# A change to a kernel

A Trainium2 kernel in raw Bass for eight cores. Each change is traced through the code before it is run; then its result is given, and at the end why.

## The inputs

From the reference program:

~~~python
D_MODEL = 1024
BATCH = 4
SEQ = 8192
DEPTH = 1
D_FF = 2816
D_CONV = D_MODEL // 2
D_POOL = D_MODEL - D_CONV
CONV_WIDTH = 31
POOL_WINDOWS = (2, 4, 8, 16)
N_POOL_GROUPS = len(POOL_WINDOWS)
POOL_GROUP = D_POOL // N_POOL_GROUPS
D_IN = 2 * D_CONV + D_POOL
RMS_EPS = 1e-6
LN_EPS = 1e-5
FFN_RES_WEIGHT = 0.5
def setup_inputs(seed: int = 0) -> dict:
    key = jax.random.key(seed)
    ks = jax.random.split(key, 24)
    f32 = jnp.float32
    def nrm(k, shape, fan_in):
        return jax.random.normal(k, shape, f32) * (fan_in ** -0.5)
    def gain(k, n):
        return 1.0 + 0.02 * jax.random.normal(k, (n,), f32)
    def bias(k, n):
        return 0.02 * jax.random.normal(k, (n,), f32)
    return {
        "x": jax.random.normal(ks[0], (BATCH, SEQ, D_MODEL), f32),
        "ffn1_norm": gain(ks[1], D_MODEL),
        "ffn1_w_gate": nrm(ks[2], (D_MODEL, D_FF), D_MODEL),
        "ffn1_w_up": nrm(ks[3], (D_MODEL, D_FF), D_MODEL),
        "ffn1_w_down": nrm(ks[4], (D_FF, D_MODEL), D_FF),
        "mix_norm": gain(ks[5], D_MODEL),
        "w_in": nrm(ks[6], (D_MODEL, D_IN), D_MODEL),
        "conv_dw": nrm(ks[7], (CONV_WIDTH, D_CONV), CONV_WIDTH),
        "conv_dw_b": bias(ks[8], D_CONV),
        "conv_ln_g": gain(ks[9], D_CONV),
        "conv_ln_b": bias(ks[10], D_CONV),
        "conv_pw": nrm(ks[11], (D_CONV, D_CONV), D_CONV),
        "pool_w": nrm(ks[12], (N_POOL_GROUPS, POOL_GROUP, POOL_GROUP), POOL_GROUP),
        "pool_scale": gain(ks[13], D_POOL),
        "w_out": nrm(ks[14], (D_CONV + D_POOL, D_MODEL), D_CONV + D_POOL),
        "ffn2_norm": gain(ks[15], D_MODEL),
        "ffn2_w_gate": nrm(ks[16], (D_MODEL, D_FF), D_MODEL),
        "ffn2_w_up": nrm(ks[17], (D_MODEL, D_FF), D_MODEL),
        "ffn2_w_down": nrm(ks[18], (D_FF, D_MODEL), D_FF),
        "final_norm": gain(ks[19], D_MODEL),
    }
~~~

## The kernel

This version passes the check below. Parts that the changes do not touch are left out, as marked.

~~~python
import numpy as np
import concourse.bass as bass
import concourse.mybir as mybir
from concourse.bass_utils import run_bass_kernel_spmd
F32 = mybir.dt.float32
BF16 = mybir.dt.bfloat16
AF = mybir.ActivationFunctionType
ALU = mybir.AluOpType
D_MODEL = 1024
D_FF = 2816
D_CONV = 512
CONV_W = 31
KC = 8
FCH = 11
CC = 4
HALO = 32
SUBW = 512
TT = 1024
NSLOT = 6
NBANK = 8
NBF = 4
NTMP = 3
NDG = 3
RMS_EPS = 1e-6
LN_EPS = 1e-5
V_FFN1, V_MIX, V_FFN2, V_FIN = 0, 8, 16, 24
V_NORM = (V_FFN1, V_MIX, V_FFN2, V_FIN)
V_CB, V_LNG, V_LNB, V_PSC = 32, 36, 40, 44
V_DW = 48
NV = V_DW + CC * CONV_W
A, B, H = 0, 1, 2
SUB_N = (SUBW, SUBW, HALO)
SUB_SL = (slice(HALO, HALO + SUBW), slice(HALO + SUBW, HALO + TT), slice(0, HALO))
GROUPS = ((0, 4), (4, 4), (8, 3))
class Once:
    def __init__(self, eng):
        self.eng, self.got = eng, {}
    def wait_ge(self, s, v):
        if self.got.get(s.name, 0) < v:
            self.got[s.name] = v
            self.eng.wait_ge(s, v)
def schedule(nt):
    out = []
    pending = []
    def flush():
        out.extend(pending)
        pending.clear()
    def ffn(j, f, subs):
        for s in subs:
            for fc in range(8):
                out.append(("up", j, f, s, fc))
                if s != H and fc == 5:
                    flush()
        for s in subs:
            for fc in range(8, 11):
                out.append(("up", j, f, s, fc))
        for dg in range(2):
            for s in subs:
                for dl in range(4):
                    out.append(("down", j, f, s, 0, dg * 4 + dl))
        for g0, nf in GROUPS:
            for s in subs:
                for fi in range(nf):
                    out.append(("up", j, f, s, FCH + g0 + fi))
        for s in subs:
            for dg in range(2):
                for dl in range(4):
                    out.append(("down", j, f, s, 1, dg * 4 + dl))
                if dg == 0 and s != H:
                    flush()
            if f == 0:
                pending.append(("norm", j, 1, s))
            else:
                out.append(("norm", j, 3, s))
                out.append(("out", j, s))
                if j + 1 < nt:
                    out.append(("load", j + 1, s))
                    pending.append(("norm", j + 1, 0, s))
    for j in range(nt):
        subs = (H, A, B) if j == 0 else (A, B)
        if j == 0:
            for s in subs:
                out.append(("load", 0, s))
            for s in subs:
                out.append(("norm", 0, 0, s))
        ffn(j, 0, subs)
        for s in subs:
            for c in range(CC):
                out.append(("ag", j, s, c))
                if s == A and c == 1:
                    flush()
            for c in range(CC):
                out.append(("p", j, s, c))
            if s == A:
                out.append(("hist", j, A))
        for c in range(CC):
            out.append(("conv", j, A, c))
# ... lines 98 to 109 left out
        for dc in range(KC):
# ... lines 111 to 113 left out
            out.append(("pw", j, B, c))
        for g in range(CC):
            out.append(("pool", j, B, g))
        out.append(("norm", j, 2, A))
        for dc in range(KC):
            out.append(("wo", j, B, dc))
        pending.append(("norm", j, 2, B))
        ffn(j, 1, (A, B))
    flush()
    return out
def bank_table(steps):
    tab = {}
    turns = [0] * NBANK
    held = set()
    at = 0
    def give(lab, hold=False):
        nonlocal at
        while at in held:
            at = (at + 1) % NBANK
        tab[lab] = (at, turns[at])
        turns[at] += 1
        if hold:
            held.add(at)
        at = (at + 1) % NBANK
    for st in steps:
        kind = st[0]
        if kind == "up":
            give(("gate",) + st[1:])
            give(("upm",) + st[1:])
        elif kind == "ag":
            give(("a",) + st[1:])
            give(("g",) + st[1:])
        elif kind == "conv":
            give(st, hold=True)
        elif kind == "evac":
            give(("s1",) + st[1:], hold=True)
            give(("s2",) + st[1:], hold=True)
            for c in range(CC):
                held.discard(tab[("conv",) + st[1:] + (c,)][0])
        elif kind == "ln":
            held.discard(tab[("s1",) + st[1:]][0])
            held.discard(tab[("s2",) + st[1:]][0])
        elif kind in ("norm", "down", "p", "pw", "pool", "wo"):
            give(st)
    return tab
def weight_order(nt):
    out = []
    for j in range(nt):
        for f in (0, 1):
            nm = ("ffn1", "ffn2")[f]
            for half in range(2):
                for g, (g0, nf) in enumerate(GROUPS):
                    fc = half * FCH + g0
                    end = fc + nf - 1
                    out.append((("g", j, f, half, g), nm + "_g", 0, 8, fc * 128, nf * 128, ("gate", j, f, B, end)))
                    out.append((("u", j, f, half, g), nm + "_u", 0, 8, fc * 128, nf * 128, ("upm", j, f, B, end)))
                for dg in range(2):
                    for q, (k0, nk) in enumerate(((0, 8), (8, 3))):
                        out.append((("d", j, f, half, dg, q), nm + "_d", (half * FCH + k0) * 128, nk, dg * 512, 512,
                                    ("down", j, f, B, half, dg * 4 + 3)))
            if f == 0:
                out.append((("wa", j), "w_in", 0, 8, 0, 512, ("a", j, B, 3)))
                out.append((("wg", j), "w_in", 0, 8, 512, 512, ("g", j, B, 3)))
                out.append((("wp", j), "w_in", 0, 8, 1024, 512, ("p", j, B, 3)))
                out.append((("pw", j), "conv_pw", 0, 4, 0, 512, ("pw", j, B, 3)))
                out.append((("pl", j), "pool_w", 0, 4, 0, 128, ("pool", j, B, 3)))
                out.append((("wo", j, 0), "w_out", 0, 8, 0, 512, ("wo", j, B, 3)))
                out.append((("wo", j, 1), "w_out", 0, 8, 512, 512, ("wo", j, B, 7)))
    return out
def build_program(nt=4):
    TOK = nt * TT
    nc = bass.Bass("TRN2", target_bir_lowering=False)
    def din(name, shape):
        return nc.dram_tensor(name, list(shape), F32, kind="ExternalInput").ap()
    xT_d = din("xT", [D_MODEL, HALO + TOK])
    pos_d = din("pos", [128, 16])
    vecs_d = din("vecs", [128, NV])
    ident_d = din("ident", [128, 128])
    W = {}
# ... lines 193 to 197 left out
    W["conv_pw"] = din("conv_pw", [D_CONV, D_CONV])
    W["pool_w"] = din("pool_w", [4 * 128, 128])
    W["w_out"] = din("w_out", [D_MODEL, D_MODEL])
    outT_d = nc.dram_tensor("outT", [D_MODEL, TOK], F32, kind="ExternalOutput").ap()
    WCOLS = HALO + TT
    sb = nc.alloc_sbuf_tensor
    xT = sb("xT_sb", [128, KC, WCOLS], F32)
    hT = sb("hT_sb", [128, KC, WCOLS], BF16)
    actT = sb("actT_sb", [128, FCH, WCOLS], BF16)
    wring = [sb(f"wr{i}", [128, 8, 512], BF16) for i in range(NSLOT)]
    bfr = [sb(f"bfr{i}", [128, SUBW], BF16) for i in range(NBF)]
    tmpf = [sb(f"tmpf{i}", [128, SUBW], F32) for i in range(NTMP)]
    stt = [sb(f"stt{i}", [128, SUBW], F32) for i in range(2)]
    lnM = sb("lnM", [128, SUBW], F32)
    lnV = sb("lnV", [128, SUBW], F32)
    ubuf = [sb(f"ubuf{i}", [128, CC, HALO + SUBW], BF16) for i in range(2)]
    pbuf = [sb(f"pbuf{i}", [128, CC, 16 + SUBW], F32) for i in range(2)]
    psc = [sb(f"psc{i}", [128, 16 + SUBW], F32) for i in range(2)]
    convo = sb("convo", [128, CC, SUBW], F32)
    yb = sb("yb", [128, CC, SUBW], BF16)
    mixed = [sb(f"mixed{i}", [128, SUBW], BF16) for i in range(2)]
    catT = sb("catT", [128, 2 * CC, SUBW], BF16)
    dgr = [sb(f"dgr{i}", [128, 8, 128], BF16) for i in range(NDG)]
    dgp = [sb(f"dgp{i}", [128, 8, 128], BF16) for i in range(NDG)]
    vecs = sb("vecs_sb", [128, NV], F32)
    wh = sb("wh_sb", [128, CC * CONV_W], F32)
    ones = sb("ones_sb", [128, 128], BF16)
    ident = sb("ident_sb", [128, 128], BF16)
    identf = sb("identf_sb", [128, 128], F32)
# ... lines 227 to 229 left out
    fix = sb("fix_sb", [128, 16], F32)
    bank = [nc.alloc_psum_tensor(f"bank{i}", [128, SUBW], F32) for i in range(NBANK)]
    sem = nc.alloc_semaphore
    bank_full = [sem(f"bank_full{i}") for i in range(NBANK)]
    bank_free = [sem(f"bank_free{i}") for i in range(NBANK)]
    w_full = [sem(f"w_full{i}") for i in range(NSLOT)]
    x_in = [[sem(f"x_in{s}_{c}") for c in range(KC)] for s in range(3)]
    x_out = [[sem(f"x_out{s}_{c}") for c in range(KC)] for s in range(2)]
    c_vecs, c_pos, c_ident = sem("c_vecs"), sem("c_pos"), sem("c_ident")
    const_ready = sem("const_ready")
    sq_done = sem("sq_done")
    sq_used = sem("sq_used")
    rstd_done = sem("rstd_done")
    h_done = sem("h_done")
# ... lines 244 to 256 left out
    BANK = bank_table(steps)
    worder = weight_order(nt)
    WN = {w[0]: n for n, w in enumerate(worder)}
    norms = [st for st in steps if st[0] == "norm"]
    NORM = {st: i for i, st in enumerate(norms)}
    SQ = {}
# ... lines 263 to 267 left out
    SQ_USED = {}
# ... lines 269 to 280 left out
    TMP = {}
# ... lines 282 to 288 left out
    HN = {st: i for i, st in enumerate(st for st in norms if st[2] < 3)}
    FIN = {(st[1], st[3]): i for i, st in enumerate(st for st in norms if st[2] == 3)}
    LN = {(st[1], st[2]): i for i, st in enumerate(st for st in steps if st[0] == "ln")}
    HIST = {(st[1], st[2]): i for i, st in enumerate(st for st in steps if st[0] == "hist")}
    def full_of(lab):
        b, u = BANK[lab]
        return bank_full[b], u + 1
    def free_of(lab):
        b, u = BANK[lab]
        return bank_free[b], u + 1
    def tmp_free(k):
        lab = tmp_labels[k - NTMP]
        if lab[0] == "up":
            return free_of(("upm",) + lab[1:])
        if lab[0] == "ag":
            return free_of(("a",) + lab[1:])
        return y_done, LN[(lab[1], lab[2])] * CC + lab[3] + 1
    def h_label(j, n, s):
        return ("norm", j, n, s)
    def x_done(j, n, s, c):
        if n == 0:
            return x_in[s][c], 16 * (j + 1)
        if n == 1:
            return free_of(("down", j, 0, s, 1, c))
        if n == 2:
            return free_of(("wo", j, s, c))
        return free_of(("down", j, 1, s, 1, c))
    def pe_program(t):
        need = Once(t)
        def open_bank(lab):
            b, u = BANK[lab]
            if u:
                need.wait_ge(bank_free[b], u)
            return bank[b], bank_full[b]
        def weights(key):
            n = WN[key]
            need.wait_ge(w_full[n % NSLOT], 16 * (n // NSLOT + 1))
            return wring[n % NSLOT]
        need.wait_ge(const_ready, 4)
        dg_n = [0, 0]
        for st in steps:
            kind, j = st[0], st[1]
            if kind == "norm":
                n = SUB_N[st[3]]
                ps, full = open_bank(st)
                for c in range(KC):
                    q = SQ[st + (c,)]
                    need.wait_ge(sq_done, q + 1)
                    ins = t.matmul(ps[:, 0:n], lhsT=ones[:], rhs=bfr[q % NBF][:, 0:n], start=(c == 0), stop=(c == 7))
                    if c < 7:
# ... lines 339 to 341 left out
            elif kind == "up":
                _, _, f, s, fc = st
                n, sl = SUB_N[s], SUB_SL[s]
                half, r = divmod(fc, FCH)
                g, fi = divmod(r, 4)
                for nm, key in (("gate", "g"), ("upm", "u")):
                    w = weights((key, j, f, half, g))
                    ps, full = open_bank((nm,) + st[1:])
                    need.wait_ge(h_done, KC * (HN[h_label(j, 2 * f, s)] + 1))
                    for k in range(KC):
                        ins = t.matmul(ps[:, 0:n], lhsT=w[:, k, fi * 128:(fi + 1) * 128], rhs=hT[:, k, sl],
                                       start=(k == 0), stop=(k == KC - 1))
                    ins.then_inc(full, 1)
            elif kind == "down":
# ... lines 356 to 360 left out
                ps, full = open_bank(st)
                need.wait_ge(*free_of(("upm", j, f, s, half * FCH + FCH - 1)))
                for fl in range(FCH):
                    w = w0 if fl < 8 else w1
# ... lines 365 to 367 left out
            elif kind == "ag":
                _, _, s, c = st
                n, sl = SUB_N[s], SUB_SL[s]
                for nm, key in (("a", "wa"), ("g", "wg")):
                    w = weights((key, j))
                    ps, full = open_bank((nm,) + st[1:])
                    need.wait_ge(h_done, KC * (HN[h_label(j, 1, s)] + 1))
                    for k in range(KC):
                        ins = t.matmul(ps[:, 0:n], lhsT=w[:, k, c * 128:(c + 1) * 128], rhs=hT[:, k, sl],
# ... lines 377 to 412 left out
            elif kind == "evac":
                p1, full1 = open_bank(("s1",) + st[1:])
                p2, full2 = open_bank(("s2",) + st[1:])
                for c in range(2 * CC):
                    q = SQ[st + (c,)]
                    ps, full = (p1, full1) if c % 2 == 0 else (p2, full2)
                    need.wait_ge(sq_done, q + 1)
                    ins = t.matmul(ps[:], lhsT=ones[:], rhs=bfr[q % NBF][:], start=(c < 2), stop=(c >= 6))
                    if c < 6:
# ... lines 422 to 453 left out
    def act_program(a):
        need = Once(a)
        need.wait_ge(const_ready, 4)
        need.wait_ge(c_vecs, 16)
        for st in steps:
            kind, j = st[0], st[1]
            if kind == "norm":
                _, _, nn, s = st
                n, sl, i = SUB_N[s], SUB_SL[s], NORM[st]
                for c in range(KC):
                    q = SQ[st + (c,)]
                    need.wait_ge(*x_done(j, nn, s, c))
                    if q >= NBF:
                        need.wait_ge(*SQ_USED[q - NBF])
                    a.activation(out=bfr[q % NBF][:, 0:n], in_=xT[:, c, sl], func=AF.Square).then_inc(sq_done, 1)
                need.wait_ge(*full_of(st))
                if i >= 2:
                    old = norms[i - 2]
                    if old[2] < 3:
                        need.wait_ge(h_done, KC * (HN[old] + 1))
                    else:
                        need.wait_ge(fin_done, KC * (FIN[(old[1], old[3])] + 1))
                b = BANK[st][0]
                r = stt[i % 2]
                a.activation(out=r[:, 0:n], in_=bank[b][:, 0:n], func=AF.Ln, scale=1.0 / D_MODEL,
                             bias=epsc[:, 0:1]).then_inc(bank_free[b], 1)
                need.wait_ge(*free_of(st))
                a.activation(out=r[:, 0:n], in_=r[:, 0:n], func=AF.Exp, scale=-0.5).then_inc(rstd_done, 1)
            elif kind == "up":
                n, k = SUB_N[st[3]], TMP[st]
                lab = ("gate",) + st[1:]
                b = BANK[lab][0]
                need.wait_ge(*full_of(lab))
                if k >= NTMP:
                    need.wait_ge(*tmp_free(k))
                a.activation(out=tmpf[k % NTMP][:, 0:n], in_=bank[b][:, 0:n], func=AF.Silu).then_inc(bank_free[b], 1)
            elif kind == "ag":
                n, k = SUB_N[st[2]], TMP[st]
                lab = ("g",) + st[1:]
                b = BANK[lab][0]
                need.wait_ge(*full_of(lab))
                need.wait_ge(*tmp_free(k))
                a.activation(out=tmpf[k % NTMP][:, 0:n], in_=bank[b][:, 0:n], func=AF.Tanh,
                             scale=0.5).then_inc(bank_free[b], 1)
            elif kind == "p":
                _, _, s, c = st
                b = BANK[st][0]
                need.wait_ge(*full_of(st))
                if s == H:
                    a.activation(out=pbuf[0][:, c, 0:16], in_=bank[b][:, 16:32],
                                 func=AF.Identity).then_inc(bank_free[b], 1)
                else:
                    if j > 0:
                        need.wait_ge(mixed_done, (2 * (j - 1) + s + 1) * CC)
                        need.wait_ge(hist_done, 2 * (HIST[(j - 1, s)] + 1))
                    a.activation(out=pbuf[s][:, c, 16:16 + SUBW], in_=bank[b][:],
                                 func=AF.Identity).then_inc(bank_free[b], 1)
            elif kind == "evac":
                s = st[2]
                e = LN[(j, s)]
                for c in range(CC):
                    lab = ("conv", j, s, c)
                    b = BANK[lab][0]
                    need.wait_ge(*full_of(lab))
                    if e > 0:
                        need.wait_ge(ln_t, 2 * CC * e)
                    a.activation(out=convo[:, c, :], in_=bank[b][:], func=AF.Identity,
                                 bias=vecs[:, V_CB + c:V_CB + c + 1]).then_inc(bank_free[b], 1)
                    need.wait_ge(*free_of(lab))
                    q = SQ[st + (2 * c,)]
                    need.wait_ge(*SQ_USED[q - NBF])
                    a.activation(out=bfr[q % NBF][:], in_=convo[:, c, :], func=AF.Copy).then_inc(sq_done, 1)
                    need.wait_ge(*SQ_USED[q + 1 - NBF])
                    a.activation(out=bfr[(q + 1) % NBF][:], in_=convo[:, c, :], func=AF.Square).then_inc(sq_done, 1)
            elif kind == "ln":
                s = st[2]
                e = LN[(j, s)]
                need.wait_ge(*free_of(("s2", j, s)))
                a.activation(out=lnV[:], in_=lnV[:], func=AF.Ln, bias=epsc[:, 1:2]).then_inc(lnv_done, 1)
                need.wait_ge(lnv_done, 2 * e + 1)
                a.activation(out=lnV[:], in_=lnV[:], func=AF.Exp, scale=-0.5).then_inc(lnv_done, 1)
                for c in range(CC):
# ... lines 536 to 539 left out
                    a.activation(out=yb[:, c, :], in_=tmpf[k % NTMP][:], func=AF.Silu,
                                 scale=vecs[:, V_LNG + c:V_LNG + c + 1],
                                 bias=vecs[:, V_LNB + c:V_LNB + c + 1]).then_inc(y_done, 1)
            elif kind == "pw":
                _, _, s, co = st
                b = BANK[st][0]
                need.wait_ge(*full_of(st))
                if (j, s) != (0, A):
                    need.wait_ge(*full_of(("wo", j if s == B else j - 1, A if s == B else B, KC - 1)))
                a.activation(out=catT[:, co, :], in_=bank[b][:], func=AF.Copy).then_inc(bank_free[b], 1)
            elif kind == "pool":
                _, _, s, g = st
                b = BANK[st][0]
                need.wait_ge(*full_of(st))
                a.activation(out=catT[:, CC + g, :], in_=bank[b][:], func=AF.Identity,
                             scale=vecs[:, V_PSC + g:V_PSC + g + 1]).then_inc(bank_free[b], 1)
    def dve_program(v):
        need = Once(v)
# ... lines 558 to 563 left out
        for i in range(2):
            v.memset(psc[i][:], 0.0).then_inc(tree, 1)
            n_tree[0] += 1
        need.wait_ge(c_ident, 16)
        v.tensor_copy(out=ident[:], in_=identf[:]).then_inc(const_ready, 1)
        need.wait_ge(c_vecs, 16)
        v.tensor_scalar(out=wh[:], in0=vecs[:, V_DW:V_DW + CC * CONV_W], scalar1=0.5, scalar2=None,
# ... lines 571 to 577 left out
        need.wait_ge(const_ready, 10)
        def diag(c):
            for j0 in range(0, CONV_W, 8):
                nj = min(8, CONV_W - j0)
                k = dg_n[0]
                dg_n[0] += 1
                if k >= NDG:
                    need.wait_ge(*DG_USED[0][k - NDG])
                wsl = wh[:, c * CONV_W + j0:c * CONV_W + j0 + nj]
                v.tensor_tensor(out=dgr[k % NDG][:, 0:nj, :], in0=ident[:].unsqueeze(1).to_broadcast([128, nj, 128]),
                                in1=wsl.unsqueeze(2).to_broadcast([128, nj, 128]),
                                op=ALU.mult).then_inc(dg_done[0], 1)
        for st in steps:
            kind, j = st[0], st[1]
            if kind == "norm" and st[2] < 3:
# ... lines 593 to 595 left out
                if nn == 0 and j > 0:
                    need.wait_ge(*full_of(("upm", j - 1, 1, s, 2 * FCH - 1)))
                elif nn == 1:
                    need.wait_ge(*full_of(("upm", j, 0, s, 2 * FCH - 1)))
                elif nn == 2:
                    need.wait_ge(*full_of(("p", j, s, CC - 1)))
                for c in range(KC):
                    need.wait_ge(*x_done(j, nn, s, c))
                    col = V_NORM[nn] + c
                    v.scalar_tensor_tensor(out=hT[:, c, sl], in0=xT[:, c, sl], scalar=vecs[:, col:col + 1],
                                           in1=stt[i % 2][:, 0:n], op0=ALU.mult, op1=ALU.mult).then_inc(h_done, 1)
            elif kind == "up":
                _, _, f, s, fc = st
                n, sl, k = SUB_N[s], SUB_SL[s], TMP[st]
                half, fl = divmod(fc, FCH)
                lab = ("upm",) + st[1:]
                b = BANK[lab][0]
                need.wait_ge(*full_of(lab))
                need.wait_ge(*free_of(("gate",) + st[1:]))
                if half == 1:
                    need.wait_ge(*full_of(("down", j, f, s, 0, KC - 1)))
                elif f == 1:
                    need.wait_ge(*full_of(("down", j, 0, s, 1, KC - 1)))
                elif j > 0:
                    need.wait_ge(*full_of(("down", j - 1, 1, s, 1, KC - 1)))
                v.tensor_tensor(out=actT[:, fl, sl], in0=bank[b][:, 0:n], in1=tmpf[k % NTMP][:, 0:n],
                                op=ALU.mult).then_inc(bank_free[b], 1)
            elif kind == "down":
                _, _, f, s, half, dc = st
                n, sl = SUB_N[s], SUB_SL[s]
                b = BANK[st][0]
                need.wait_ge(*full_of(st))
                if half == 1:
                    need.wait_ge(*free_of(("down", j, f, s, 0, dc)))
                elif f == 1:
                    need.wait_ge(*free_of(("wo", j, s, dc)))
                v.scalar_tensor_tensor(out=xT[:, dc, sl], in0=bank[b][:, 0:n], scalar=0.5, in1=xT[:, dc, sl],
                                       op0=ALU.mult, op1=ALU.add).then_inc(bank_free[b], 1)
            elif kind == "ag":
                _, _, s, c = st
                n, k = SUB_N[s], TMP[st]
                b = BANK[("a",) + st[1:]][0]
                need.wait_ge(*full_of(("a",) + st[1:]))
                need.wait_ge(*free_of(("g",) + st[1:]))
                ui = 1 if s == B else 0
                c0 = 0 if s == H else HALO
                if j > 0:
                    need.wait_ge(*full_of(("conv", j - 1, s, c)))
                    need.wait_ge(hist_done, 2 * (HIST[(j - 1, s)] + 1))
                v.scalar_tensor_tensor(out=ubuf[ui][:, c, c0:c0 + n], in0=tmpf[k % NTMP][:, 0:n], scalar=1.0,
                                       in1=bank[b][:, 0:n], op0=ALU.add, op1=ALU.mult).then_inc(bank_free[b], 1)
            elif kind == "conv" and st[3] < 2:
                diag(st[3])
            elif kind == "ln":
                s = st[2]
                e = LN[(j, s)]
                b1, b2 = BANK[("s1", j, s)][0], BANK[("s2", j, s)][0]
                need.wait_ge(*full_of(("s1", j, s)))
                if e > 0:
                    need.wait_ge(ln_t, 2 * CC * e)
# ... lines 656 to 659 left out
                need.wait_ge(lnmv_done, e + 1)
                need.wait_ge(*full_of(("s2", j, s)))
                v.scalar_tensor_tensor(out=lnV[:], in0=bank[b2][:], scalar=1.0 / D_CONV, in1=lnV[:], op0=ALU.mult,
                                       op1=ALU.subtract).then_inc(bank_free[b2], 1)
# ... lines 664 to 676 left out
            elif kind == "pool":
                _, _, s, g = st
                m = (2 * j + s) * CC + g
                L = 16 + SUBW
# ... lines 681 to 697 left out
                if m >= 2:
                    m0 = m - 2
                    need.wait_ge(*full_of(("pool", m0 // (2 * CC), (m0 // CC) % 2, m0 % CC)))
                first = j == 0 and s == A
                ins = v.scalar_tensor_tensor(out=mixed[m % 2][:], in0=src[:, 16:16 + SUBW], scalar=1.0 / 2 ** (g + 1),
                                             in1=pbuf[s][:, g, 16:16 + SUBW], op0=ALU.mult, op1=ALU.subtract)
                ins.then_inc(tree if first else mixed_done, 1)
                if first:
                    n_tree[0] += 1
                    need.wait_ge(tree, n_tree[0])
                    v.tensor_tensor(out=fix[:], in0=src[:, 16:32], in1=rcnt[:, g, :], op=ALU.mult).then_inc(tree, 1)
                    n_tree[0] += 1
                    need.wait_ge(tree, n_tree[0])
                    v.tensor_tensor(out=mixed[m % 2][:, 0:16], in0=fix[:], in1=pbuf[s][:, g, 16:32],
                                    op=ALU.subtract).then_inc(mixed_done, 1)
            elif kind == "wo":
                _, _, s, dc = st
                sl = SUB_SL[s]
                b = BANK[st][0]
                need.wait_ge(*full_of(st))
                need.wait_ge(*free_of(("down", j, 0, s, 1, dc)))
                v.tensor_tensor(out=xT[:, dc, sl], in0=bank[b][:], in1=xT[:, dc, sl],
                                op=ALU.add).then_inc(bank_free[b], 1)
            elif kind == "out":
                s = st[2]
                sl = SUB_SL[s]
                nst = ("norm", j, 3, s)
                need.wait_ge(rstd_done, NORM[nst] + 1)
                for c in range(KC):
                    need.wait_ge(*x_done(j, 3, s, c))
                    v.scalar_tensor_tensor(out=xT[:, c, sl], in0=xT[:, c, sl], scalar=vecs[:, V_FIN + c:V_FIN + c + 1],
                                           in1=stt[NORM[nst] % 2][:], op0=ALU.mult, op1=ALU.mult).then_inc(fin_done, 1)
    DG_USED = ([], [])
    dg_count = [0, 0]
    for st in steps:
        if st[0] == "conv":
            own = 1 if st[3] >= 2 else 0
# ... lines 735 to 740 left out
    def pool_program(p):
        need = Once(p)
        w_n = [0]
        dg_n = [0]
        def load_weights(upto):
            while w_n[0] < min(upto, len(worder)):
                n = w_n[0]
                w_n[0] += 1
                if n >= NSLOT:
                    need.wait_ge(*full_of(worder[n - NSLOT][6]))
                _, name, r0, nk, c0, ncols, _ = worder[n]
                src = W[name][r0:r0 + nk * 128, c0:c0 + ncols].rearrange("(k p) c -> p k c", p=128)
                p.dma_start(out=wring[n % NSLOT][:, 0:nk, 0:ncols], in_=src).then_inc(w_full[n % NSLOT], 16)
        load_weights(NSLOT)
        need.wait_ge(const_ready, 10)
        for st in steps:
            kind, j = st[0], st[1]
            if kind == "hist":
                s = st[2]
                nu = 1 - s
# ... lines 761 to 764 left out
                if s == B or j > 0:
                    jj = j if s == B else j - 1
                    for c in range(CC):
                        need.wait_ge(*full_of(("conv", jj, nu, c)))
                p.tensor_copy(out=ubuf[nu][:, :, 0:HALO], in_=ubuf[s][:, :, SUBW:SUBW + HALO]).then_inc(hist_done, 1)
                for c in range(CC):
                    need.wait_ge(*free_of(("p", j, s, c)))
                if s == B or j > 0:
                    need.wait_ge(mixed_done, (2 * jj + nu + 1) * CC)
                p.tensor_copy(out=pbuf[nu][:, :, 0:16], in_=pbuf[s][:, :, SUBW:SUBW + 16]).then_inc(hist_done, 1)
            elif kind == "conv" and st[3] >= 2:
                _, _, s, c = st
# ... lines 777 to 790 left out
                _, _, f, s, fc = st
                if s == B and fc == 2 * FCH - 1:
                    load_weights(WN[("wp", j)] + 1 if f == 0 else WN[("d", j, 1, 1, 1, 1)] + 3)
        load_weights(len(worder))
    def sp_program(e):
        need = Once(e)
        e.dma_start(out=vecs[:], in_=vecs_d).then_inc(c_vecs, 16)
        e.dma_start(out=posb[:], in_=pos_d).then_inc(c_pos, 16)
        e.dma_start(out=identf[:], in_=ident_d).then_inc(c_ident, 16)
        for st in steps:
            kind, j = st[0], st[1]
            if kind == "load":
                s = st[2]
                n, sl = SUB_N[s], SUB_SL[s]
                d0 = 0 if s == H else HALO + j * TT + s * SUBW
                for c in range(KC):
                    if j > 0:
                        need.wait_ge(x_out[s][c], 16 * j)
                    e.dma_start(out=xT[:, c, sl], in_=xT_d[c * 128:(c + 1) * 128, d0:d0 + n]).then_inc(x_in[s][c], 16)
            elif kind == "out":
                s = st[2]
                t0 = j * TT + s * SUBW
                for c in range(KC):
                    need.wait_ge(fin_done, KC * FIN[(j, s)] + c + 1)
                    e.dma_start(out=outT_d[c * 128:(c + 1) * 128, t0:t0 + SUBW],
                                in_=xT[:, c, SUB_SL[s]]).then_inc(x_out[s][c], 16)
        for s in (A, B):
            for c in range(KC):
                need.wait_ge(x_out[s][c], 16 * nt)
    with nc.Block() as block:
        block.tensor(pe_program)
        block.scalar(act_program)
        block.vector(dve_program)
        block.gpsimd(pool_program)
        block.sync(sp_program)
    return nc
_CACHE = {}
def _pack_vecs(ffn1_norm, mix_norm, ffn2_norm, final_norm, conv_dw_b, conv_ln_g, conv_ln_b, pool_scale, conv_dw):
    v = np.zeros((128, NV), np.float32)
    def put(col, a):
        a = np.asarray(a, np.float32)
        k = a.shape[0] // 128
        v[:, col:col + k] = a.reshape(k, 128).T
# ... lines 834 to 844 left out
def kernel(x, ffn1_norm, ffn1_w_gate, ffn1_w_up, ffn1_w_down, mix_norm, w_in,
# ... lines 846 to 851 left out
    TOK = T // per_b
    ntiles = TOK // TT
    key = ntiles
    if key not in _CACHE:
# ... lines 856 to 888 left out
~~~

## The check

Each version is built for the chip and then run in the instruction-level simulator with its race detector on. The run must end, and the outputs must be finite and agree with the reference within bounds. A version can fail by a data race, a semaphore race, a deadlock, NaN or inf, wrong values, a read of memory that it has not written, or a refusal by the build. The simulator fills memory that was never written with NaN and refuses most reads of bytes that still belong to an earlier tile.

## Change 1, to the kernel above

~~~diff
--- before.py
+++ after.py
@@ -31,6 +31,8 @@
 A, B, H = 0, 1, 2
 SUB_N = (SUBW, SUBW, HALO)
 SUB_SL = (slice(HALO, HALO + SUBW), slice(HALO + SUBW, HALO + TT), slice(0, HALO))
+NX = 3
+NFIRST = 4
 GROUPS = ((0, 4), (4, 4), (8, 3))
 class Once:
     def __init__(self, eng):
@@ -41,16 +43,18 @@
             self.eng.wait_ge(s, v)
 def schedule(nt):
     out = []
-    pending = []
-    def flush():
+    early, late = [], []
+    def flush(pending):
         out.extend(pending)
         pending.clear()
     def ffn(j, f, subs):
         for s in subs:
             for fc in range(8):
                 out.append(("up", j, f, s, fc))
-                if s != H and fc == 5:
-                    flush()
+                if s == A and fc == 1:
+                    flush(early)
+                if s == A and fc == 5:
+                    flush(late)
         for s in subs:
             for fc in range(8, 11):
                 out.append(("up", j, f, s, fc))
@@ -66,29 +70,40 @@
             for dg in range(2):
                 for dl in range(4):
                     out.append(("down", j, f, s, 1, dg * 4 + dl))
-                if dg == 0 and s != H:
-                    flush()
+                if dg == 0 and s == A and f == 1 and j + 1 < nt:
+                    out.append(("norm", j + 1, 0, A))
+                if dg == 0 and s != A:
+                    flush(late)
             if f == 0:
-                pending.append(("norm", j, 1, s))
+                late.append(("norm", j, 1, s))
+            elif s == A:
+                late.append(("norm", j, 3, A))
+                late.append(("out", j, A))
+                if j + 1 < nt:
+                    late.append(("load", j + 1, B))
             else:
-                out.append(("norm", j, 3, s))
-                out.append(("out", j, s))
+                early.append(("norm", j, 3, B))
+                early.append(("out", j, B))
+                if j + 2 < nt:
+                    early.append(("load", j + 2, A))
                 if j + 1 < nt:
-                    out.append(("load", j + 1, s))
-                    pending.append(("norm", j + 1, 0, s))
+                    late.append(("norm", j + 1, 0, B))
     for j in range(nt):
-        subs = (H, A, B) if j == 0 else (A, B)
+        subs = (A, B, H) if j == 0 else (A, B)
         if j == 0:
             for s in subs:
                 out.append(("load", 0, s))
-            for s in subs:
-                out.append(("norm", 0, 0, s))
+            if nt > 1:
+                out.append(("load", 1, A))
+            out.append(("norm", 0, 0, A))
+            late.append(("norm", 0, 0, B))
+            late.append(("norm", 0, 0, H))
         ffn(j, 0, subs)
         for s in subs:
             for c in range(CC):
                 out.append(("ag", j, s, c))
                 if s == A and c == 1:
-                    flush()
+                    flush(late)
             for c in range(CC):
                 out.append(("p", j, s, c))
             if s == A:
@@ -117,9 +132,9 @@
         out.append(("norm", j, 2, A))
         for dc in range(KC):
             out.append(("wo", j, B, dc))
-        pending.append(("norm", j, 2, B))
+        late.append(("norm", j, 2, B))
         ffn(j, 1, (A, B))
-    flush()
+    flush(early)
     return out
 def bank_table(steps):
     tab = {}
@@ -201,7 +216,8 @@
     outT_d = nc.dram_tensor("outT", [D_MODEL, TOK], F32, kind="ExternalOutput").ap()
     WCOLS = HALO + TT
     sb = nc.alloc_sbuf_tensor
-    xT = sb("xT_sb", [128, KC, WCOLS], F32)
+    xbuf = [sb(f"x{i}_sb", [128, KC, SUBW], F32) for i in range(NX)]
+    xhalo = sb("xh_sb", [128, KC, HALO], F32)
     hT = sb("hT_sb", [128, KC, WCOLS], BF16)
     actT = sb("actT_sb", [128, FCH, WCOLS], BF16)
     wring = [sb(f"wr{i}", [128, 8, 512], BF16) for i in range(NSLOT)]
@@ -213,10 +229,11 @@
     ubuf = [sb(f"ubuf{i}", [128, CC, HALO + SUBW], BF16) for i in range(2)]
     pbuf = [sb(f"pbuf{i}", [128, CC, 16 + SUBW], F32) for i in range(2)]
     psc = [sb(f"psc{i}", [128, 16 + SUBW], F32) for i in range(2)]
-    convo = sb("convo", [128, CC, SUBW], F32)
-    yb = sb("yb", [128, CC, SUBW], BF16)
+    flat = actT[:].rearrange("p k c -> p (k c)")
+    convo = flat[:, 0:2 * CC * SUBW].bitcast(F32).rearrange("p (k c) -> p k c", k=CC)
+    yb = flat[:, 2 * CC * SUBW:3 * CC * SUBW].rearrange("p (k c) -> p k c", k=CC)
+    catT = flat[:, 3 * CC * SUBW:5 * CC * SUBW].rearrange("p (k c) -> p k c", k=2 * CC)
     mixed = [sb(f"mixed{i}", [128, SUBW], BF16) for i in range(2)]
-    catT = sb("catT", [128, 2 * CC, SUBW], BF16)
     dgr = [sb(f"dgr{i}", [128, 8, 128], BF16) for i in range(NDG)]
     dgp = [sb(f"dgp{i}", [128, 8, 128], BF16) for i in range(NDG)]
     vecs = sb("vecs_sb", [128, NV], F32)
@@ -233,8 +250,9 @@
     bank_full = [sem(f"bank_full{i}") for i in range(NBANK)]
     bank_free = [sem(f"bank_free{i}") for i in range(NBANK)]
     w_full = [sem(f"w_full{i}") for i in range(NSLOT)]
-    x_in = [[sem(f"x_in{s}_{c}") for c in range(KC)] for s in range(3)]
-    x_out = [[sem(f"x_out{s}_{c}") for c in range(KC)] for s in range(2)]
+    x_in = [[sem(f"x_in{i}_{c}") for c in range(KC)] for i in range(NX)]
+    xh_in = sem("xh_in")
+    x_out = [[sem(f"x_out{i}_{c}") for c in range(KC)] for i in range(NX)]
     c_vecs, c_pos, c_ident = sem("c_vecs"), sem("c_pos"), sem("c_ident")
     const_ready = sem("const_ready")
     sq_done = sem("sq_done")
@@ -305,9 +323,13 @@
         return y_done, LN[(lab[1], lab[2])] * CC + lab[3] + 1
     def h_label(j, n, s):
         return ("norm", j, n, s)
+    def x_of(j, s):
+        return xhalo if s == H else xbuf[(2 * j + s) % NX]
     def x_done(j, n, s, c):
         if n == 0:
-            return x_in[s][c], 16 * (j + 1)
+            if s == H:
+                return xh_in, 16
+            return x_in[(2 * j + s) % NX][c], 16 * ((2 * j + s) // NX + 1)
         if n == 1:
             return free_of(("down", j, 0, s, 1, c))
         if n == 2:
@@ -320,9 +342,13 @@
             if u:
                 need.wait_ge(bank_free[b], u)
             return bank[b], bank_full[b]
-        def weights(key):
+        def weights(key, fi=NFIRST - 1):
             n = WN[key]
-            need.wait_ge(w_full[n % NSLOT], 16 * (n // NSLOT + 1))
+            if n < 2:
+                need.wait_ge(w_full[n], 16 * (fi + 1))
+            else:
+                first = NFIRST - 1 if n % NSLOT < 2 else 0
+                need.wait_ge(w_full[n % NSLOT], 16 * (n // NSLOT + 1 + first))
             return wring[n % NSLOT]
         need.wait_ge(const_ready, 4)
         dg_n = [0, 0]
@@ -345,7 +371,7 @@
                 half, r = divmod(fc, FCH)
                 g, fi = divmod(r, 4)
                 for nm, key in (("gate", "g"), ("upm", "u")):
-                    w = weights((key, j, f, half, g))
+                    w = weights((key, j, f, half, g), fi)
                     ps, full = open_bank((nm,) + st[1:])
                     need.wait_ge(h_done, KC * (HN[h_label(j, 2 * f, s)] + 1))
                     for k in range(KC):
@@ -465,7 +491,7 @@
                     need.wait_ge(*x_done(j, nn, s, c))
                     if q >= NBF:
                         need.wait_ge(*SQ_USED[q - NBF])
-                    a.activation(out=bfr[q % NBF][:, 0:n], in_=xT[:, c, sl], func=AF.Square).then_inc(sq_done, 1)
+                    a.activation(out=bfr[q % NBF][:, 0:n], in_=x_of(j, s)[:, c, :], func=AF.Square).then_inc(sq_done, 1)
                 need.wait_ge(*full_of(st))
                 if i >= 2:
                     old = norms[i - 2]
@@ -602,7 +628,7 @@
                 for c in range(KC):
                     need.wait_ge(*x_done(j, nn, s, c))
                     col = V_NORM[nn] + c
-                    v.scalar_tensor_tensor(out=hT[:, c, sl], in0=xT[:, c, sl], scalar=vecs[:, col:col + 1],
+                    v.scalar_tensor_tensor(out=hT[:, c, sl], in0=x_of(j, s)[:, c, :], scalar=vecs[:, col:col + 1],
                                            in1=stt[i % 2][:, 0:n], op0=ALU.mult, op1=ALU.mult).then_inc(h_done, 1)
             elif kind == "up":
                 _, _, f, s, fc = st
@@ -622,14 +648,15 @@
                                 op=ALU.mult).then_inc(bank_free[b], 1)
             elif kind == "down":
                 _, _, f, s, half, dc = st
-                n, sl = SUB_N[s], SUB_SL[s]
+                n = SUB_N[s]
                 b = BANK[st][0]
                 need.wait_ge(*full_of(st))
                 if half == 1:
                     need.wait_ge(*free_of(("down", j, f, s, 0, dc)))
                 elif f == 1:
                     need.wait_ge(*free_of(("wo", j, s, dc)))
-                v.scalar_tensor_tensor(out=xT[:, dc, sl], in0=bank[b][:, 0:n], scalar=0.5, in1=xT[:, dc, sl],
+                xs = x_of(j, s)[:, dc, :]
+                v.scalar_tensor_tensor(out=xs, in0=bank[b][:, 0:n], scalar=0.5, in1=xs,
                                        op0=ALU.mult, op1=ALU.add).then_inc(bank_free[b], 1)
             elif kind == "ag":
                 _, _, s, c = st
@@ -712,20 +739,20 @@
                                     op=ALU.subtract).then_inc(mixed_done, 1)
             elif kind == "wo":
                 _, _, s, dc = st
-                sl = SUB_SL[s]
+                xs = x_of(j, s)[:, dc, :]
                 b = BANK[st][0]
                 need.wait_ge(*full_of(st))
                 need.wait_ge(*free_of(("down", j, 0, s, 1, dc)))
-                v.tensor_tensor(out=xT[:, dc, sl], in0=bank[b][:], in1=xT[:, dc, sl],
+                v.tensor_tensor(out=xs, in0=bank[b][:], in1=xs,
                                 op=ALU.add).then_inc(bank_free[b], 1)
             elif kind == "out":
                 s = st[2]
-                sl = SUB_SL[s]
+                xs = x_of(j, s)
                 nst = ("norm", j, 3, s)
                 need.wait_ge(rstd_done, NORM[nst] + 1)
                 for c in range(KC):
                     need.wait_ge(*x_done(j, 3, s, c))
-                    v.scalar_tensor_tensor(out=xT[:, c, sl], in0=xT[:, c, sl], scalar=vecs[:, V_FIN + c:V_FIN + c + 1],
+                    v.scalar_tensor_tensor(out=xs[:, c, :], in0=xs[:, c, :], scalar=vecs[:, V_FIN + c:V_FIN + c + 1],
                                            in1=stt[NORM[nst] % 2][:], op0=ALU.mult, op1=ALU.mult).then_inc(fin_done, 1)
     DG_USED = ([], [])
     dg_count = [0, 0]
@@ -751,6 +778,19 @@
                 _, name, r0, nk, c0, ncols, _ = worder[n]
                 src = W[name][r0:r0 + nk * 128, c0:c0 + ncols].rearrange("(k p) c -> p k c", p=128)
                 p.dma_start(out=wring[n % NSLOT][:, 0:nk, 0:ncols], in_=src).then_inc(w_full[n % NSLOT], 16)
+        def first_weights(piece):
+            cols = slice(piece * 128, (piece + 1) * 128)
+            for n, name in enumerate(("ffn1_g", "ffn1_u")):
+                src = W[name][:, cols].rearrange("(k p) c -> p k c", p=128)
+                p.dma_start(out=wring[n][:, :, cols], in_=src).then_inc(w_full[n], 16)
+        first_weights(0)
+        for c in range(KC):
+            need.wait_ge(x_in[0][c], 16)
+        for piece in range(1, NFIRST):
+            first_weights(piece)
+        w_n[0] = 2
+        for c in range(KC):
+            need.wait_ge(x_in[1][c], 16)
         load_weights(NSLOT)
         need.wait_ge(const_ready, 10)
         for st in steps:
@@ -794,29 +834,39 @@
         load_weights(len(worder))
     def sp_program(e):
         need = Once(e)
+        e.dma_start(out=identf[:], in_=ident_d).then_inc(c_ident, 16)
         e.dma_start(out=vecs[:], in_=vecs_d).then_inc(c_vecs, 16)
         e.dma_start(out=posb[:], in_=pos_d).then_inc(c_pos, 16)
-        e.dma_start(out=identf[:], in_=ident_d).then_inc(c_ident, 16)
         for st in steps:
             kind, j = st[0], st[1]
             if kind == "load":
                 s = st[2]
-                n, sl = SUB_N[s], SUB_SL[s]
-                d0 = 0 if s == H else HALO + j * TT + s * SUBW
+                i, turn = (2 * j + s) % NX, (2 * j + s) // NX
+                if s == H:
+                    need.wait_ge(w_full[1], 16 * NFIRST)
+                    e.dma_start(out=xhalo[:], in_=xT_d[:, 0:HALO].rearrange("(k p) c -> p k c", p=128)).then_inc(xh_in, 16)
+                    continue
+                if j == 0 and s == B:
+                    need.wait_ge(w_full[1], 16 * NFIRST)
+                if j == 1 and s == A:
+                    need.wait_ge(*full_of(("down", 0, 0, B, 0, 0)))
+                d0 = HALO + j * TT + s * SUBW
                 for c in range(KC):
-                    if j > 0:
-                        need.wait_ge(x_out[s][c], 16 * j)
-                    e.dma_start(out=xT[:, c, sl], in_=xT_d[c * 128:(c + 1) * 128, d0:d0 + n]).then_inc(x_in[s][c], 16)
+                    if turn > 0:
+                        need.wait_ge(x_out[i][c], 16 * turn)
+                    e.dma_start(out=xbuf[i][:, c, :],
+                                in_=xT_d[c * 128:(c + 1) * 128, d0:d0 + SUBW]).then_inc(x_in[i][c], 16)
             elif kind == "out":
                 s = st[2]
+                i = (2 * j + s) % NX
                 t0 = j * TT + s * SUBW
                 for c in range(KC):
                     need.wait_ge(fin_done, KC * FIN[(j, s)] + c + 1)
                     e.dma_start(out=outT_d[c * 128:(c + 1) * 128, t0:t0 + SUBW],
-                                in_=xT[:, c, SUB_SL[s]]).then_inc(x_out[s][c], 16)
-        for s in (A, B):
+                                in_=xbuf[i][:, c, :]).then_inc(x_out[i][c], 16)
+        for i in range(NX):
             for c in range(KC):
-                need.wait_ge(x_out[s][c], 16 * nt)
+                need.wait_ge(x_out[i][c], 16 * ((2 * nt - 1 - i) // NX + 1))
     with nc.Block() as block:
         block.tensor(pe_program)
         block.scalar(act_program)
~~~

### Trace

1. Diff in order.
- Constants: `NX = 3`, `NFIRST = 4`.
- `schedule`: `pending` splits into `early` and `late`; the first tile's order becomes (A, B, H); norm, out and load steps move.
- Buffers: `xT` becomes `xbuf[0..2]` plus `xhalo`; `convo`, `yb` and `catT` become views of `actT`.
- Semaphores: `x_in` and `x_out` are per slot and chunk; `xh_in` is new.
- `x_of` and `x_done` use slot `(2*j+s) % NX`.
- `weights` takes `fi`, with new thresholds on `w_full`.
- ACT and DVE operands go through `x_of`.
- Pool: `first_weights` sends 128-column pieces of ring slots 0 and 1.
- SP: constant order, gated loads, slot-based outs and tail waits.

2. Space. Per partition, x goes from 8·1056·4 = 33792 bytes to 3·8·512·4 + 8·32·4 = 50176. Removed: 8192 (`convo`) + 4096 (`yb`) + 8192 (`catT`) = 20480. The total shrinks by 4096 bytes.

3. Views. `actT` has 11·1056 = 11616 bf16 per partition. `convo` covers 0..4095, read as 2048 fp32 = 4·512; `yb` 4096..6143; `catT` 6144..10239. All lie inside and do not overlap, and 4-byte alignment holds at offset 0.

4. Does `convo` overwrite activations still being read? ACT's evac waits `full_of(("conv", j, s, c))`. PE issues every down of `ffn(j, 0)` before conv, and the Trainium skill's TensorE page states that matmuls complete in program order, so the reads of `actT` are over. In the other direction, DVE's up in f=1 waits `full_of(upm)`, and that matmul follows the last wo on PE, which read `catT`. The pw matmuls that read `yb` are earlier still. DVE's `convo` reads feed `tmpf`, then `y_done`, then pw. The aliasing is ordered as far as the printed lines show; part of the ln code is left out.

5. x slots. Tile index q = 2j+s. `load(1, A)` uses slot 2, turn 0. `load(1, B)` is q=3, slot 0, turn 1: it waits `x_out[0][c] >= 16`, from out(0,A), which stands just before it in `late`. `load(2, A)` is q=4, slot 1: its out(0,B) precedes it in `early`. Last, q=7 is slot 1, turn 2, needing 32; out(2,A), q=4, is the second out there. Tail counts for nt=4 are 3, 3 and 2 outs in slots 0, 1, 2, matching q = {0,3,6}, {1,4,7}, {2,5}. `x_done` thresholds 16, 32, 48 follow the turn. Closed by the `x_out` waits.

6. Schedule order. For j=0, norms B and H come out at A's fc=5, before up B. In the downs of f=0, B's dg=0 flush emits norm(0,1,A), H's emits norm(0,1,B), and ag A at c=1 emits norm(0,1,H), before ag H. In f=1, norm(j+1,0,A) comes after A's first four downs of half 1; every up of that FFN is already ahead of it, and DVE still waits `full_of(upm, j, 1, A, 21)`. Norm order there is 2A, 2B, (j+1)0A, 3A, 3B, (j+1)0B; the `norms[i - 2]` waits on `stt` follow that list, choosing `h_done` or `fin_done` by kind. Lines of `schedule` in the mixing part are left out; nothing is concluded about them.

7. Could startup lock up? Pool sends piece 0, then waits `x_in[0][c] >= 16`; SP's load(0,A) has no wait. Pool then sends pieces 1 to 3. SP's load(0,B) waits `w_full[1] >= 64`, reached by those four DMAs. Pool then waits `x_in[1]`, which load(0,B) posts. load(1,A) waits for a down of B, which needs x A, x B and weights, all issued earlier. No cycle.

8. Later weight thresholds. For n=6, slot 0: `first` = 3, so 16·(1+1+3) = 80, being four pieces plus one load. For n=2: 16. Before the n=6 DMA, pool waits `full_of(worder[0][6])`, so the total is consistent at those points.

9. Intermediate weight thresholds: what meets `need.wait_ge(w_full[n], 16 * (fi + 1))`? Slot 0 receives four DMAs, each `.then_inc(w_full[n], 16)`:
- piece 0, columns 0..127;
- after the `x_in[0]` waits, `for piece in range(1, NFIRST): first_weights(piece)` sends pieces 1, 2 and 3 with no wait between them.

PE's up(0,0,A,fc) with fc = 0..3 waits 16, 32, 48, 64 in turn, and reads columns `fi * 128:(fi + 1) * 128`.

10. Does issue order on the Pool queue save it? A DMA's 16 is made of up to sixteen separate +1 writes, one per SDMA engine. The skill's DMA page warns that when two DMAs in flight share one semaphore, a wait for 16·(k+1) can pass before DMA k has fully landed, because the next one's early completions fill the count, and it asks for one semaphore per in-flight slot. Here the value 32 can be piece 0's 16, ten from piece 1 and six from piece 2. PE would then read piece 1's columns while they are still arriving. The value 48 is alike, with pieces 2 and 3.

11. Is another guard on PE's path? Before these matmuls PE waits `const_ready`, `bank_free`, `h_done` and `w_full` only. `h_done` depends on x slot 0, not on the weight pieces. The `x_in[0]` waits do not show that piece 0 landed, so even 16 can be mixed. Only 64 is unambiguous. The suspicion stands, for both slots 0 and 1. It contrasts with `x_in`, where each chunk keeps its own semaphore, and with the ordinary ring, whose next DMA waits for the slot's consumer, long after the earlier DMA landed.

12. Other DMA waits. SP's `w_full[1] >= 64` takes the full sum. `xh_in` has one DMA. `x_out` has one DMA in flight per slot and chunk, since reuse goes through the next load's wait.

13. Weighing. The aliasing of `actT` is the largest new hazard but is ordered by PE's completion and the `full_of` waits; slots and startup hold. The partial thresholds on `w_full[0]` and `w_full[1]` are the fault met first, in the first up matmuls. The same ambiguity leaves the weight bytes unordered against PE's reads, but the wait itself is met by increments of different DMAs, so the forecast is a semaphore race.

Verdict before the run: it fails with a semaphore race (chance of passing: 10 in 100).

### Result

The version failed with a semaphore race.

~~~text
SemaphoreRace: PE (I-63) waits for semaphore $116 w_full0 >= 16, which can be met by Pool (I-19720) (incremented it to 16) and also by Pool (I-19730) (incremented it to 32): on hardware the wait may pass after either.
~~~

## Trying a fix

Steps 9 to 11 found it: I-63 is PE's piece 0 wait, I-19720 and I-19730 Pool's piece 0 and 1 DMAs on `w_full0`. Each piece needs its own semaphore. Separately, `(A, B, H)` lets ring slots be refilled after B's label while H still reads; B must come last.

~~~diff
--- before.py
+++ after.py
@@ -90,5 +90,5 @@
                     late.append(("norm", j + 1, 0, B))
     for j in range(nt):
-        subs = (A, B, H) if j == 0 else (A, B)
+        subs = (A, H, B) if j == 0 else (A, B)
         if j == 0:
             for s in subs:
@@ -251,4 +251,5 @@
     bank_free = [sem(f"bank_free{i}") for i in range(NBANK)]
     w_full = [sem(f"w_full{i}") for i in range(NSLOT)]
+    w_first = [[sem(f"w_first{n}_{i}") for i in range(NFIRST)] for n in range(2)]
     x_in = [[sem(f"x_in{i}_{c}") for c in range(KC)] for i in range(NX)]
     xh_in = sem("xh_in")
@@ -346,8 +347,8 @@
             n = WN[key]
             if n < 2:
-                need.wait_ge(w_full[n], 16 * (fi + 1))
+                need.wait_ge(w_first[n][fi], 16)
             else:
-                first = NFIRST - 1 if n % NSLOT < 2 else 0
-                need.wait_ge(w_full[n % NSLOT], 16 * (n // NSLOT + 1 + first))
+                turn = n // NSLOT + (0 if n % NSLOT < 2 else 1)
+                need.wait_ge(w_full[n % NSLOT], 16 * turn)
             return wring[n % NSLOT]
         need.wait_ge(const_ready, 4)
@@ -783,5 +784,5 @@
             for n, name in enumerate(("ffn1_g", "ffn1_u")):
                 src = W[name][:, cols].rearrange("(k p) c -> p k c", p=128)
-                p.dma_start(out=wring[n][:, :, cols], in_=src).then_inc(w_full[n], 16)
+                p.dma_start(out=wring[n][:, :, cols], in_=src).then_inc(w_first[n][piece], 16)
         first_weights(0)
         for c in range(KC):
@@ -844,9 +845,11 @@
                 i, turn = (2 * j + s) % NX, (2 * j + s) // NX
                 if s == H:
-                    need.wait_ge(w_full[1], 16 * NFIRST)
+                    for piece in range(NFIRST):
+                        need.wait_ge(w_first[1][piece], 16)
                     e.dma_start(out=xhalo[:], in_=xT_d[:, 0:HALO].rearrange("(k p) c -> p k c", p=128)).then_inc(xh_in, 16)
                     continue
                 if j == 0 and s == B:
-                    need.wait_ge(w_full[1], 16 * NFIRST)
+                    for piece in range(NFIRST):
+                        need.wait_ge(w_first[1][piece], 16)
                 if j == 1 and s == A:
                     need.wait_ge(*full_of(("down", 0, 0, B, 0, 0)))
~~~

Every first piece now has one DMA on its own semaphore, so 16 has one meaning; slots 0 and 1 count from 16 again at n = 6 and 7. With H between A and B, the B labels cover the last reader, and B's bank waits put H's halo writes before conv. Eight semaphores are added. Left-out mixing lines and the `actT` views remain the risk, but a pass is likelier than not. Chance of passing: 77 in 100.

The patched version passed the check.

The run confirms the two parts of the patch together, the semaphores and the order, and neither alone; the patched version was not run on a chip. The patch cures the fault: each piece has its own semaphore. "B must come last" is too strong: with `(A, B, H)` kept, `weight_order` could name H in the first tile's `ffn1` and `w_in` labels. The patch gives up B's place before H in the first tile's steps and loads.

## Why change 1 failed

A wait for at least a count of DMA increments is safe only if every increment that it does not count is ordered after the wait or after the increments that it counts. Here Pool issues piece 1 on `w_full0` with no wait for piece 0, and nothing orders it after PE's wait. The message reports this for piece 0 and piece 1, and the Trainium skill's DMA page gives the reason. Before the change each ring slot had one load in flight, because the next waited for `full_of(worder[n - NSLOT][6])`.

A second rule shows in the code, though no message reached it: a release label must name the slot's last reader or a step ordered after it. The order `(H, A, B)` made B that reader before the change.

By the skill page, PE on a chip could read weight columns still arriving (not run).

The trace in hindsight. The forecast was right; steps 9 to 11 decided it, and the message confirms that 16 is ambiguous.

Step 8's totals are right, but it does not ask whether the label it quotes names the slot's last reader, and step 11's "whose next DMA waits for the slot's consumer" is false for the first tile. The n=6 DMA waits `full_of(worder[0][6])`, which is `("gate", 0, 0, B, 3)`. With `subs = (A, B, H)`, H's `up` with `fc` 0 to 3 comes after B's and still reads the weights first loaded into slot 0. Nothing holds the reload until H's matmuls are done, so the weights can be overwritten before H reads them. The trace did not see this second fault; the patched version closes it with `(A, H, B)`.

Step 7's "all issued earlier" is too strong: the down weights, n=6 and n=7, are not among the loads of `load_weights(NSLOT)`; they follow later on Pool, each behind a matmul of B, which does not by itself make a cycle. The step also leaves out x H: PE runs H's `up` steps before that down, and SP issues H's load before `load(1, A)`. Step 11's list of PE's waits omits the norm's `sq_done`, which says nothing about the weight pieces either. Step 6 set the left-out lines of `schedule` aside. The failing run does not settle the `actT` aliasing; the patched version keeps it and passes.

To carry over. When one load is split into DMAs that share a semaphore, check every wait below the full sum for a DMA that is ordered neither after the wait nor after the DMAs it counts; when the order of consumers changes, check that each buffer's release label still names the last reader or a step ordered after it.
